# A change to a kernel

A Trainium2 kernel in Tile. Each change is traced through the code before it is run; then its result is given, and at the end why.

## The inputs

From the reference program:

~~~python
D_MODEL = 1024
BATCH = 1
SEQ = 512
DEPTH = 2
CONV_WIDTH = 512
CONV_KSIZE = 3
ATTN_HEADS = 8
HEAD_DIM = 64
ATTN_WIDTH = ATTN_HEADS * HEAD_DIM
IDX_HEADS = 8
IDX_DIM = 64
INDEX_TOPK = 256
Q_BLOCK = 128
ROPE_THETA = 10000.0
POOL_WINDOWS = (2, 4, 8, 16)
POOL_GROUPS = 4
POOL_WIDTH = 512
POOL_GROUP_DIM = POOL_WIDTH // POOL_GROUPS
N_BRANCHES = 3
RMS_EPS = 1e-6
IN_SPLITS = (CONV_WIDTH, CONV_WIDTH, CONV_WIDTH, CONV_WIDTH,
             ATTN_WIDTH, ATTN_WIDTH, ATTN_WIDTH, ATTN_WIDTH,
             IDX_HEADS * IDX_DIM, IDX_DIM, IDX_HEADS,
             POOL_WIDTH, POOL_WIDTH,
             N_BRANCHES * D_MODEL)
IN_WIDTH = 4 * CONV_WIDTH + 4 * ATTN_WIDTH + IDX_HEADS * IDX_DIM + IDX_DIM + IDX_HEADS + 2 * POOL_WIDTH + N_BRANCHES * D_MODEL
kernel_name = "hybrid_gated_conv_dsa_pool_trunk"
_drawn_inputs = setup_inputs
def setup_inputs(seed: int = 0) -> dict:
    key = jax.random.key(seed)
    ks = jax.random.split(key, 13)
    f32 = jnp.float32
    L = DEPTH
    return {
        "x": jax.random.normal(ks[0], (BATCH, SEQ, D_MODEL), f32),
        "norm_g": 1.0 + 0.1 * jax.random.normal(ks[1], (L, D_MODEL), f32),
        "w_in": jax.random.normal(ks[2], (L, D_MODEL, IN_WIDTH), f32) * D_MODEL ** -0.5,
        "conv_w": jax.random.normal(ks[3], (L, CONV_KSIZE, CONV_WIDTH), f32) * CONV_KSIZE ** -0.5,
        "w_out_conv": jax.random.normal(ks[4], (L, CONV_WIDTH, D_MODEL), f32) * CONV_WIDTH ** -0.5,
        "q_norm_g": 1.0 + 0.1 * jax.random.normal(ks[5], (L, HEAD_DIM), f32),
        "k_norm_g": 1.0 + 0.1 * jax.random.normal(ks[6], (L, HEAD_DIM), f32),
        "w_out_attn": jax.random.normal(ks[7], (L, ATTN_WIDTH, D_MODEL), f32) * ATTN_WIDTH ** -0.5,
        "pool_w": jax.random.normal(ks[8], (L, POOL_GROUPS, POOL_GROUP_DIM, POOL_GROUP_DIM), f32) * POOL_GROUP_DIM ** -0.5,
        "pool_scale": 1.0 + 0.1 * jax.random.normal(ks[9], (L, POOL_WIDTH), f32),
        "w_out_pool": jax.random.normal(ks[10], (L, POOL_WIDTH, D_MODEL), f32) * POOL_WIDTH ** -0.5,
        "w_o": jax.random.normal(ks[11], (L, D_MODEL, D_MODEL), f32) * D_MODEL ** -0.5,
    }
def setup_inputs(seed=0):
    import zlib
    import numpy as np
    out = dict(_drawn_inputs(seed))
    spreads = {}
    factors = {'q_norm_g': 6.33, 'k_norm_g': 7.092}
    for name, (base, spread) in spreads.items():
        noise = np.random.default_rng([zlib.crc32(name.encode()), seed]).standard_normal(out[name].shape)
        drawn = base * np.exp(spread * noise) if base else spread * noise
        out[name] = __import__('jax').numpy.asarray(drawn.astype(out[name].dtype))
    for name, factor in factors.items():
        out[name] = (out[name] * factor).astype(out[name].dtype)
    return out
~~~

## The kernel

This version passes the check below. Parts that the changes do not touch are left out, as marked.

~~~python
from collections import deque
import concourse.bass as bass
import concourse.tile as tile
from concourse import mybir
from concourse._compat import with_exitstack
F32 = mybir.dt.float32
F32R = mybir.dt.float32r
# ... lines 8 to 15 stand in the diff
KT = D // P
DEPTH = 2
# ... lines 18 to 61 stand in the diff
    dve, act, pe, gp = nc.vector, nc.scalar, nc.tensor, nc.gpsimd
    ct = cp.tile([P, C_END], F32, name="ct")
    vt = cp.tile([P, DEPTH, V_END], F32, name="vt")
    cos, sin = ct[:, C_COS:C_COS + S], ct[:, C_SIN:C_SIN + S]
    ident = ct[:, C_ID:C_ID + P]
    ones = ct[:, C_ONE:C_ONE + P]
    blk = ct[:, C_BLK:C_BLK + P]
    cau = ct[:, C_CAU:C_CAU + P]
    eps = ct[:, C_EPS:C_EPS + 1]
    uid = [0]
    def nm(s):
        uid[0] += 1
# ... lines 74 to 79 stand in the diff
        return pp.tile([P, S], F32, tag="pj", name=nm("pj"), bufs=4)
    def sc():
        return pp.tile([P, S], F32, tag="sc", name=nm("sc"), bufs=2)
    def pt():
        return pp.tile([P, 4, P], F32, tag="pt", name=nm("pt"), bufs=1)
# ... lines 85 to 101 stand in the diff
        i = state["used"]
        state["used"] += 1
        while state["next"] <= min(i + LOOK - 1, DEPTH * NCHUNK - 1):
# ... lines 105 to 124 stand in the diff
            dve.tensor_tensor(out=lo, in0=src, in1=hi.bitcast(F32), op=ALU.subtract)
        else:
            act.activation(hi, src, AF.Copy, scale=scale)
            dve.scalar_tensor_tensor(lo, src, scale, hi.bitcast(F32), op0=ALU.mult, op1=ALU.subtract)
    xh = {}
    def load_x(l, k, xt):
        g = vt[:, l, V_G + k:V_G + k + 1]
        hi = cp.tile([P, S], F32R, name=nm("xhi"), tag=f"xhi{k}")
        lo = cp.tile([P, S], F32R, name=nm("xlo"), tag=f"xlo{k}")
        split(hi, lo, xt, g)
        xh[k] = (hi, lo)
        sq = W()
        act.activation(sq, xt, AF.Square)
        if k == 0:
            xh["ss"] = cp.tile([P, S], F32, name=nm("ss"), tag="ss")
            gp.tensor_copy(xh["ss"], sq)
        else:
            gp.tensor_tensor(out=xh["ss"], in0=xh["ss"], in1=sq, op=ALU.add)
    def rsqrt(dst, ps, inv_n):
        s, y, h = W(), W(), W()
        act.activation(y, ps, AF.Abs_reciprocal_sqrt, bias=eps, scale=inv_n)
        dve.tensor_scalar(h, ps, -0.5 * inv_n, -0.5 * EPS, op0=ALU.mult, op1=ALU.add)
        dve.tensor_tensor(out=s, in0=y, in1=y, op=ALU.mult)
        dve.tensor_tensor(out=h, in0=h, in1=s, op=ALU.mult)
        dve.scalar_tensor_tensor(dst, h, 1.5, y, op0=ALU.add, op1=ALU.mult)
    xs = dp.tile([KT, P, S], F32, name="xs")
    load(vt, vecs)
    for k in range(KT):
        if k in (0, 2, 4):
            prep(state["next"])
            state["next"] += 1
        xt = W()
        load(xt, xT[k])
        load_x(0, k, xt)
    load(ct, cst)
    def project(src=lambda k: xh[k]):
        hi, lo = take()
        ps = pj()
        for k in range(KT):
            c = slice(k * P, (k + 1) * P)
            mm3(ps, hi[:, c], lo[:, c], *src(k), k == 0, k == KT - 1)
        return ps
    def wavefront(n, src, head):
        ws = [take() for _ in range(n)]
        pss = [pj() for _ in range(n)]
        ks = [[k for k in range(KT) if k != KT - 1], [KT - 1]]
        order = [(u, k) for k in range(KT) for u in range(n)] if head else [(u, k) for part in ks for u in range(n) for k in part]
        for u, k in order:
            c = slice(k * P, (k + 1) * P)
# ... lines 174 to 180 stand in the diff
        def rope(A, B, c, s, gA=None, gB=None):
            t = [W() for _ in range(4)]
            for i, (u, m, g) in enumerate(((A, c, gA), (B, s, gB), (B, c, gB), (A, s, gA))):
                if g is None:
                    dve.tensor_tensor(out=t[i], in0=u, in1=m, op=ALU.mult)
                else:
                    dve.scalar_tensor_tensor(t[i], u, g, m, op0=ALU.mult, op1=ALU.mult)
            dve.tensor_tensor(out=t[0], in0=t[0], in1=t[1], op=ALU.subtract)
            dve.tensor_tensor(out=t[2], in0=t[2], in1=t[3], op=ALU.add)
            return t[0], t[2]
# ... lines 191 to 197 stand in the diff
        def move(pairs):
            for d, u in pairs:
                load(d.bitcast(F32), u.bitcast(F32))
        def stack(A, B):
            st = big()
            hs = halves(A, B)
            move([(st[32 * r:32 * r + 32, j], hs[r % 2][32 * j:32 * j + 32, r // 2]) for j in range(4) for r in range(4)])
            return st
        iq = [stack(*rope(pa0, pb0, cos, sin))]
        rb = xh["ss"]
        ps_r = sc()
        mm(ps_r, ones, rb, True, True)
        rsqrt(rb, ps_r, 1.0 / D)
        rc, rs = W(), W()
        dve.tensor_tensor(out=rc, in0=rb, in1=cos, op=ALU.mult)
        dve.tensor_tensor(out=rs, in0=rb, in1=sin, op=ALU.mult)
        pa = project()
        tk = [W() for _ in range(4)]
        for i, (r0, m) in enumerate(((0, rc), (32, rs), (32, rc), (0, rs))):
            dve.tensor_tensor(out=tk[i][:32], in0=raw_ik[r0:r0 + 32], in1=m[r0:r0 + 32], op=ALU.mult)
        iwt = W()
        dve.tensor_tensor(out=iwt[64:72], in0=raw_ik[64:72], in1=rb[64:72], op=ALU.mult)
        dve.tensor_tensor(out=iwt[64:72], in0=iwt[64:72], in1=rb[64:72], op=ALU.mult)
        dve.tensor_tensor(out=tk[0][:32], in0=tk[0][:32], in1=tk[1][:32], op=ALU.subtract)
        dve.tensor_tensor(out=tk[2][:32], in0=tk[2][:32], in1=tk[3][:32], op=ALU.add)
        ik = big()
        a, b = halves(tk[0], tk[2], 32)
        move([(ik[q:q + 32, 0:2], w[:32]) for q, w in ((0, a), (32, b))] + [(ik[64:, 0:2], ik[:64, 0:2])])
        pb = project()
        iq.append(stack(*rope(pa, pb, cos, sin)))
        iw = cp.tile([P, 4, 8], F32, name=nm("iw"), tag="iw")
        rcol = cp.tile([P, 4], F32, name=nm("rcol"), tag="rcol")
        def columns():
            pw = pt()
            for t in range(1, 4):
                transpose(pw[:, t, :8], iwt[64:72, t * P:(t + 1) * P], 8)
            act.activation(iw[:, 1:], pw[:, 1:, :8], AF.Copy, scale=float(64 ** -0.5 * 8 ** -0.5))
            ptr = pt()
# ... lines 236 to 242 stand in the diff
                w = (b + 1) * P
                score = bias[b]
                for h in range(8):
                    ps = sc()
# ... lines 247 to 259 stand in the diff
                for _ in range(16):
# ... lines 261 to 282 stand in the diff
                for e, g in enumerate(gs):
                    d = d2 + e
                    py = pj()
                    for k in range(4):
# ... lines 287 to 310 stand in the diff
                b = wk.tile([P, S + 16], F32, name=nm("zz"), tag="z", bufs=3)
                lo = 2 * n - 1
                dve.tensor_tensor(out=b[:, lo:], in0=a[:, lo:], in1=a[:, lo - n:S + 16 - n], op=ALU.add)
                a = b
                n *= 2
            m = W()
            dve.scalar_tensor_tensor(m, a[:, 16:], 1.0 / win, u[:, 16:], op0=ALU.mult, op1=ALU.subtract)
# ... lines 318 to 324 stand in the diff
            def mix(i=i, mh=mh, ml=ml, th=th, yh=yh, yl=yl):
                pm = sc()
                c = slice(i * P, (i + 1) * P)
                mm(pm, pwh[:, c], mh, True, False)
                mm(pm, pwh[:, c], ml, False, False)
# ... lines 330 to 344 stand in the diff
            gp.tensor_tensor(out=s0, in0=s0, in1=s1, op=ALU.add)
            def rest():
                ps = sc()
                mm(ps, blk, s0, True, True)
                y = W()
                rsqrt(y, ps, 1.0 / 64)
                c, s = W(), W()
# ... lines 352 to 358 stand in the diff
                st = bp.tile([P, 2, 4, S], F32R, tag="k", name=nm("k"), bufs=1)
                hs = halves(A, B)
                move([(st[32 * r:32 * r + 32, :, j], hs[r][32 * j:32 * j + 32]) for j in range(4) for r in range(2)]
                     + [(st[64:], st[:64])])
                quad.extend([st[:, 0], st[:, 1]])
# ... lines 364 to 372 stand in the diff
            for k2 in range(2):
                k = 2 * c + k2
                w = slice(k2 * S, (k2 + 1) * S)
                for t in range(4):
                    ts = slice(t * P, (t + 1) * P)
                    mm3(vps[t], xh[k][0][:, ts], xh[k][1][:, ts], hi[:, w], lo[:, w], k == 0, k == KT - 1)
        vv = [big(), big()]
        vv = [vv[t // 2][:, 2 * (t % 2):2 * (t % 2) + 2, :].rearrange("p a (b c d) -> p (a b) c d", c=2, d=64) for t in range(4)]
        for t in range(4):
            r = rcol[:, t:t + 1]
            src = vps[t].rearrange("p (b d) -> p b d", d=64)
            act.activation(vv[t][:, :, 0, :], src, AF.Copy, scale=r)
            dve.scalar_tensor_tensor(vv[t][:, :, 1, :], src, r, vv[t][:, :, 0, :].bitcast(F32), op0=ALU.mult, op1=ALU.subtract)
        def attention(qd, q, khh, kll):
            pts, prs = {}, {}
            def scores(j, b):
                w = (b + 1) * P
                ps = sc()
# ... lines 391 to 397 stand in the diff
                zs = sm.tile([P, 1], F32, name=nm("zs"), tag="zs")
                act.activation(pr[:, :w], pr[:, :w], AF.Exp, bias=mn, scale=-1.0, accum_out=zs)
# ... lines 400 to 406 stand in the diff
                pr = prs.pop((j, b))
                pst = pt()
                for c in range(b + 1):
                    transpose(pst[:, c, :], pr[:, c * P:(c + 1) * P])
# ... lines 411 to 417 stand in the diff
                po = pv()
                for c in range(4):
                    o = po[:, c * P:]
                    rows = slice(4 * c, 3 * c + 4)
                    vs = vv[c][:, h].rearrange("p a b -> p (a b)")
# ... lines 423 to 467 stand in the diff
            dve.scalar_tensor_tensor(y, z[:, 15:15 + S], cw(1), y, op0=ALU.mult, op1=ALU.add)
# ... lines 469 to 484 stand in the diff
        mh = [big(), big()]
        ml = [big(), big()]
        merge(yh, yl, acc, False, (mh, ml))
        src = lambda k: (mh[k // 4][:, k % 4, :], ml[k // 4][:, k % 4, :])
        def residual(d, ps):
            xt = W()
            load(xt, xT[d] if l == 0 else xs[d])
            dve.tensor_tensor(out=xt, in0=ps, in1=xt, op=ALU.add)
            if l + 1 < DEPTH:
                load(xs[d], xt)
                load_x(l + 1, d, xt)
            else:
                load(outT[d], xt)
        for d, ps in enumerate(wavefront(2, src, False)):
# ... lines 499 to 504 stand in the diff
    off = np.concatenate([[0], np.cumsum(sizes)])
    cb, cc, cx, cg, q, k, v, ag, iq, ik, iw, pu, pg, mg = off[:14]
    r = np.arange
    def ab(base, qd):
        heads = [4 * qd + j for j in range(4)]
        a = np.concatenate([base + 64 * h + r(32) for h in heads])
        return [a, a + 32]
    t = [np.concatenate([ik + r(64), iw + r(8)])]
    t += ab(iq, 0) + ab(iq, 1)
    t += ["pw"]
    for i in range(4):
        t += [b + P * i + r(P) for b in (pu, pg)]
    t += ["gC"]
    t += ab(q, 0) + ab(k, 0)
    t += ["v"] * 4
    t += [ag + P * i + r(P) for i in range(4)]
    for i in range(4):
        if i == 3:
            t += ab(q, 1) + ab(k, 1)
        t += [b + P * i + r(P) for b in (cc, cx, cb, cg)]
    t += ["gA", "gB"]
    return t, v, mg
def _layout(x, norm_g, w_in, conv_w, w_out_conv, q_norm_g, k_norm_g, w_out_attn, pool_w, pool_scale, w_out_pool, w_o):
    import numpy as np
    tiles, v0, mg0 = _columns()
    wst = np.zeros((DEPTH, NCHUNK, P, 1024), np.float32)
    outs = {"gA": (0, w_out_conv), "gB": (1, w_out_attn), "gC": (2, w_out_pool)}
    for l in range(DEPTH):
        w = w_in[l].reshape(KT, P, -1).transpose(1, 0, 2)
        n = 0
        vc = 0
        for t in tiles:
            if isinstance(t, str) and t == "v":
                wst[l, n] = w[:, 2 * vc:2 * vc + 2, v0:v0 + S].reshape(P, 1024)
                vc += 1
                n += 1
            elif isinstance(t, str) and t == "pw":
                wst[l, n, :, :S] = pool_w[l].transpose(1, 0, 2).reshape(P, S)
                n += 1
            elif isinstance(t, str):
                br, wo = outs[t]
                wo = wo[l].reshape(4, P, KT, P).transpose(1, 2, 0, 3)
                for d in range(KT):
                    c = mg0 + br * D + d * P
                    wst[l, n] = w[:, :, c:c + P].reshape(P, 1024)
                    n += 1
                    if d % 2 == 1:
                        wst[l, n] = wo[:, d - 1:d + 1].reshape(P, 1024)
                        n += 1
            else:
                wst[l, n].reshape(P, KT, P)[:, :, :len(t)] = w[:, :, t]
                n += 1
        wo = w_o[l].reshape(KT, P, KT, P).transpose(1, 2, 0, 3)
        for d in range(KT):
            wst[l, n] = wo[:, d].reshape(P, 1024)
            n += 1
        assert n == NCHUNK
    vecs = np.zeros((P, DEPTH, V_END), np.float32)
    vecs[:, :, V_G:V_G + 8] = norm_g.reshape(DEPTH, KT, P).transpose(2, 0, 1)
    vecs[:, :, V_CW:V_CW + 12] = conv_w.reshape(DEPTH, 12, P).transpose(2, 0, 1)
    vecs[:, :, V_PS:V_PS + 4] = pool_scale.reshape(DEPTH, 4, P).transpose(2, 0, 1)
    f = np.arange(P) % 32
    for col, g in ((V_QG, q_norm_g), (V_KG, k_norm_g)):
        vecs[:, :, col] = g[:, f].T
        vecs[:, :, col + 1] = g[:, f + 32].T
    xT = np.ascontiguousarray(x[0].T.reshape(KT, P, S))
    return xT, wst, vecs
def _constants():
    import numpy as np
    c = np.zeros((P, C_END), np.float32)
    inv = (np.float32(1.0) / (np.float32(10000.0) ** (np.arange(0, 64, 2, dtype=np.float32) / np.float32(64)))).astype(np.float32)
    ang = (np.arange(S, dtype=np.float32)[:, None] * inv[None, :]).astype(np.float32)
    f = np.arange(P) % 32
    c[:, C_COS:C_COS + S] = np.cos(ang).astype(np.float32).T[f]
    c[:, C_SIN:C_SIN + S] = np.sin(ang).astype(np.float32).T[f]
    c[:, C_ID:C_ID + P] = np.eye(P)
    c[:, C_ONE:C_ONE + P] = 1.0
    i = np.arange(P)
    c[:, C_BLK:C_BLK + P] = (i[:, None] // 32) == (i[None, :] // 32)
    c[:, C_CAU:C_CAU + P] = np.where(i[None, :] > i[:, None], NEG, 0.0)
# ... lines 585 to 587 left out
def kernel(**inputs):
    import numpy as np
    import concourse.bacc as bacc
    from concourse.bass_utils import run_bass_kernel_spmd
    xT, wst, vecs = _layout(**{k: np.asarray(v) for k, v in inputs.items()})
    arrays = {"in_x": xT, "in_w": wst, "in_v": vecs, "in_c": _constants()}
    nc = bacc.Bacc("TRN2", target_bir_lowering=False, num_devices=1)
    args = [nc.dram_tensor(n, a.shape, mybir.dt.from_np(a.dtype), kind="ExternalInput").ap() for n, a in arrays.items()]
    args.append(nc.dram_tensor("out_x", (KT, P, S), F32, kind="ExternalOutput").ap())
# ... lines 597 to 600 left out
    return np.ascontiguousarray(got.reshape(D, S).T)[None]
~~~

## The check

Each version is built for the chip and then run in the instruction-level simulator with its race detector on. The run must end, and the outputs must be finite and agree with the reference within bounds. A version can fail by a data race, a semaphore race, a deadlock, NaN or inf, wrong values, a read of memory that it has not written, or a refusal by the build. The simulator fills memory that was never written with NaN and refuses most reads of bytes that still belong to an earlier tile. Tile gives a tile its slot at its first write; tiles of one tag take their slots in the order in which the code first writes them, while other ready work may be reordered; a deadlock over slots is found when the kernel is built.

## Change 1, to the kernel above

~~~diff
--- before.py
+++ after.py
@@ -8,8 +8,8 @@
 AF = mybir.ActivationFunctionType
 ALU = mybir.AluOpType
 PSUM = bass.MemoryType.PSUM
-VERBOSE = 1
 LAG = 3
+VERBOSE, PASSES = 0, 4
 P = 128
 S = 512
 D = 1024
@@ -18,44 +18,267 @@
 NCHUNK = 70 + 3 * 4 + 8
 EPS = 1e-6
 NEG = -1.0e30
-RATES = dict(pool=1.2, mergeC=3.0, qk=0.4, v=3.0, agate=2.0, conv=2.2, mergeA=3.0)
 C_COS, C_SIN, C_ID, C_ONE, C_BLK, C_CAU, C_INV, C_EPS, C_END = (
     0, 512, 1024, 1152, 1280, 1408, 1536, 1552, 1553)
 V_G, V_CW, V_PS, V_QG, V_KG, V_END = 0, 8, 20, 24, 26, 28
-class Background:
-    def __init__(self):
-        self.work, self.credit, self.late, self.ticks = deque(), 0.0, [], 0
-    def defer(self, ticks, fn):
-        self.late.append((self.ticks + ticks, fn))
-    def tick(self, credit):
-        self.ticks += 1
-        due = [f for t, f in self.late if t <= self.ticks]
-        self.late = [(t, f) for t, f in self.late if t > self.ticks]
-        for f in due:
-            f()
-        self.run(credit)
-    def add(self, pieces):
-        self.work.append(pieces)
-    def run(self, credit):
-        self.credit = min(self.credit, 0.0) + credit
-        while self.work and self.credit > 0:
-            try:
-                self.credit -= next(self.work[0])
-            except StopIteration:
-                self.work.popleft()
-    def drain(self):
-        if VERBOSE:
-            print("left", sum(sum(w) for w in list(self.work)) if self.work else 0, self.credit)
-        self.run(1e9)
-        self.credit = 0.0
+class Order:
+    LAT = 0.13
+    def __init__(self, tc):
+        self.tc, self.slot = tc, {}
+        self.start = len(tc.nc.cur_bb.bb.instructions)
+    def pool(self, pool, name, bufs):
+        order = self
+        class Pool:
+            def tile(self, shape, dtype, *, name, tag=None, bufs=bufs):
+                tile = pool.tile(shape, dtype, name=name, **({} if tag is None else dict(tag=tag, bufs=bufs)))
+                order.slot[tile.tensor.name if hasattr(tile, "tensor") else tile.name] = (name if tag is None else tag, bufs)
+                return tile
+        return Pool()
+    @staticmethod
+    def region(ap):
+        t, ap, off = ap.tensor, [list(x) for x in ap.ap], ap.offset
+        row = 1
+        for n in t.shape[1:]:
+            row *= n
+        if ap[0][0] != row:
+            return t.name, (0, 1 << 30), {0: None}
+        p, f = divmod(off, row)
+        mask = 1
+        for step, n in ap[1:]:
+            m = 0
+            for i in range(n):
+                m |= mask << (i * step)
+            mask = m
+        return t.name, (p, p + ap[0][1]), mask << f
+    def read(self):
+        ops, hist, memo = [], {}, {}
+        for inst in self.tc.nc.cur_bb.bb.instructions[self.start:]:
+            kind = type(inst).__name__
+            if kind == "BassTilePoolBoundary":
+                continue
+            i = len(ops)
+            deps, tiles = set(), []
+            acc = []
+            for aps, w in ((inst.ins, False), (inst.outs, True)):
+                for a in aps:
+                    if hasattr(a, "bass_ap"):
+                        b = a.bass_ap
+                        key = (b.tensor.name, b.offset, tuple(map(tuple, b.ap)))
+                        if key not in memo:
+                            memo[key] = self.region(b)
+                        acc.append((w,) + memo[key])
+            for w, name, (p0, p1), mask in acc:
+                tiles.append(name)
+                h = hist.setdefault(name, [])
+                for j, wj, q0, q1, m in h:
+                    if (w or wj) and p0 < q1 and q0 < p1 and (isinstance(m, dict) or isinstance(mask, dict) or m & mask):
+                        deps.add(j)
+            for w, name, (p0, p1), mask in acc:
+                h = hist[name]
+                if w and not isinstance(mask, dict):
+                    h[:] = [x for x in h if not (p0 <= x[2] and x[3] <= p1 and not isinstance(x[4], dict) and (x[4] | mask) == mask)]
+                h.append((i, w, p0, p1, mask))
+            deps.discard(i)
+            ops.append((inst, kind, deps, list(dict.fromkeys(tiles))))
+        return ops
+    def cost(self, inst, kind):
+        def size(a):
+            n = 1
+            for _, k in a.bass_ap.ap[1:]:
+                n *= k
+            return n
+        aps = [a for a in inst.ins if hasattr(a, "bass_ap")]
+        out = inst.outs[0]
+        n = size(out)
+        psum = any(a.bass_ap.tensor.name.split("_")[0] in ("pj", "sc", "pt", "pv") for a in aps)
+        wide = [a for a in aps if size(a) > 1]
+        extra = len(aps) > len(wide)
+        engine = str(inst.engine).split(".")[-1]
+        if kind == "InstMatmult":
+            f32 = str(aps[0].dtype).endswith("float32")
+            c = (0.000417 * n + 0.002) * ((4 if n > 128 else 2) if f32 else 1)
+            return max(c, 0.054), 0.0
+        if kind == "InstDMACopy":
+            b = n * out.bass_ap.ap[0][1] * 4
+            return 0.65, b / 360e3
+        if engine == "Activation":
+            return 0.093 - 0.042 * psum + 0.000833 * n + 0.093 * extra, 0.0
+        if engine == "Pool":
+            return (0.1 if kind == "InstMemset" else 0.1 + 0.0022 * n), 0.0
+        if kind in ("InstMax", "InstMatchReplace"):
+            return 0.069 + 0.00104 * max(size(a) for a in aps), 0.0
+        fast = kind == "InstTensorScalarPtr" and len(wide) == 1 and not psum
+        return 0.069 + 0.00104 * n * (0.5 if fast else 1) + 0.061 * extra, 0.0
+    def play(self, ops, costs, succ, prio, users):
+        import heapq
+        n = len(ops)
+        engines = sorted({o["e"] for o in ops})
+        left = [len(o["deps"]) for o in ops]
+        ready = [0.0] * n
+        begin, end = [None] * n, [None] * n
+        free = dict.fromkeys(engines, 0.0)
+        wait = {e: [] for e in engines}
+        avail = {e: [] for e in engines}
+        live, nexta, uses = {}, {}, {t: len(u) for t, u in users.items()}
+        last = dict.fromkeys(users, 0.0)
+        has = set()
+        dma, table = 0.0, None
+        order = {e: [] for e in engines}
+        for i in range(n):
+            if left[i] == 0:
+                heapq.heappush(wait[ops[i]["e"]], (0.0, i))
+        events = [0.0]
+        releases = []
+        done = 0
+        t = 0.0
+        why = [None] * n
+        lastrel = {}
+        while done < n:
+            if not events:
+                break
+            t = heapq.heappop(events)
+            while events and events[0] <= t + 1e-9:
+                heapq.heappop(events)
+            while releases and releases[0][0] <= t + 1e-9:
+                _, tag, by = heapq.heappop(releases)
+                live[tag] -= 1
+                lastrel[tag] = by
+            again = True
+            while again:
+                again = False
+                for e in engines:
+                    while wait[e] and wait[e][0][0] <= t + 1e-9:
+                        _, i = heapq.heappop(wait[e])
+                        heapq.heappush(avail[e], (prio[i], i))
+                    if free[e] > t + 1e-9 or not avail[e]:
+                        continue
+                    kept, pick = [], None
+                    while avail[e]:
+                        x = heapq.heappop(avail[e])
+                        i = x[1]
+                        ok = True
+                        need = {}
+                        for name, tag, seq, bufs in ops[i]["slots"]:
+                            if name in has:
+                                continue
+                            k = need.get(tag, 0)
+                            if nexta.get(tag, 0) + k != seq or live.get(tag, 0) + k >= bufs:
+                                ok = False
+                                break
+                            need[tag] = k + 1
+                        if ok:
+                            pick = i
+                            break
+                        kept.append(x)
+                    for x in kept:
+                        heapq.heappush(avail[e], x)
+                    if pick is None:
+                        continue
+                    i = pick
+                    again = True
+                    for name, tag, seq, bufs in ops[i]["slots"]:
+                        if name in has:
+                            continue
+                        has.add(name)
+                        if live.get(tag, 0) == bufs - 1 and tag in lastrel:
+                            why[i] = lastrel[tag]
+                        nexta[tag] = nexta.get(tag, 0) + 1
+                        live[tag] = live.get(tag, 0) + 1
+                    c, x = costs[i]
+                    if ops[i]["table"]:
+                        if table != ops[i]["table"]:
+                            c += 1.3
+                            table = ops[i]["table"]
+                    begin[i] = t
+                    free[e] = t + c
+                    if x:
+                        a = max(t + c + 0.65, dma)
+                        dma = a + x
+                        fin = dma + 0.2
+                    else:
+                        fin = t + c
+                    end[i] = fin
+                    order[e].append(i)
+                    done += 1
+                    heapq.heappush(events, free[e])
+                    for j in succ[i]:
+                        lat = 0.0 if (ops[j]["e"] == e == "PE") else self.LAT
+                        ready[j] = max(ready[j], fin + lat)
+                        left[j] -= 1
+                        if left[j] == 0:
+                            heapq.heappush(wait[ops[j]["e"]], (ready[j], j))
+                            heapq.heappush(events, max(ready[j], t))
+                    for name in ops[i]["tiles"]:
+                        if name in uses:
+                            uses[name] -= 1
+                            last[name] = max(last[name], fin)
+                            if uses[name] == 0:
+                                heapq.heappush(releases, (last[name] + self.LAT, self.slot[name][0], i))
+                                heapq.heappush(events, last[name] + self.LAT)
+        assert done == n, ("stuck", done, n, [(e, [ops[x[1]]["tiles"] for x in avail[e]][:3]) for e in engines])
+        return max(end), begin, end, order, why
+    def arrange(self, passes=PASSES):
+        raw = self.read()
+        ops, users, seqs, place = [], {}, {}, {}
+        for i, (inst, kind, deps, tiles) in enumerate(raw):
+            alloc = []
+            for name in tiles:
+                if name in self.slot:
+                    if name not in users:
+                        tag, bufs = self.slot[name]
+                        place[name] = tag, seqs.get(tag, 0), bufs
+                        seqs[tag] = seqs.get(tag, 0) + 1
+                    users.setdefault(name, []).append(i)
+                    alloc.append((name,) + place[name])
+            table = None
+            if kind == "InstActivation":
+                f = str(inst.func).split(".")[-1]
+                table = {"Exp": "exp", "Tanh": "exp", "Abs_reciprocal_sqrt": "rsqrt"}.get(f)
+            ops.append(dict(e=str(inst.engine).split(".")[-1], deps=deps, tiles=tiles, slots=alloc, table=table))
+        n = len(ops)
+        costs = [self.cost(inst, kind) for inst, kind, _, _ in raw]
+        succ = [[] for _ in range(n)]
+        for i, o in enumerate(ops):
+            for j in o["deps"]:
+                succ[j].append(i)
+        best = None
+        prio = list(range(n))
+        for k in range(passes):
+            total, begin, end, order, why = self.play(ops, costs, succ, prio, users)
+            if VERBOSE:
+                print("pass", k, total)
+            if best is None or total < best[0]:
+                best = (total, order)
+            need = [0.0] * n
+            t = 0.0
+            for i in order["PE"]:
+                need[i] = t
+                t += costs[i][0]
+            extra = {}
+            for i, w in enumerate(why):
+                if w is not None:
+                    extra.setdefault(w, []).append(i)
+            for i in sorted(range(n), key=lambda i: -begin[i]):
+                if ops[i]["e"] == "PE":
+                    continue
+                s = [need[j] for j in succ[i] + extra.get(i, [])]
+                c, x = costs[i]
+                need[i] = (min(s) if s else t) - c - (x + 0.85 if x else 0) - self.LAT
+            prio = [float(i) if ops[i]["e"] == "PE" else need[i] for i in range(n)]
+        for e, seq in best[1].items():
+            for a, b in zip(seq, seq[1:]):
+                self.tc.add_manual_dep(raw[b][0], raw[a][0].name,
+                                       mybir.DependencyInfo(mybir.DependencyClass.NoSync, mybir.DependencyReason.DATA),
+                                       reason="order")
 @with_exitstack
 def trunk(ctx, tc, xT, wst, vecs, cst, outT):
     nc = tc.nc
-    pool = lambda name, bufs, **kw: ctx.enter_context(tc.tile_pool(name=name, bufs=bufs, **kw))
+    order = Order(tc)
+    pool = lambda name, bufs, **kw: order.pool(ctx.enter_context(tc.tile_pool(name=name, bufs=bufs, **kw)), name, bufs)
     cp = pool("cp", 1)
     wp = pool("wp", 3)
     bp = pool("bp", 8)
-    wk = pool("wk", 9)
+    wk = pool("wk", 7)
     sm = pool("sm", 4)
     pp = pool("pp", 4, space=PSUM)
     dp = pool("dp", 1, space=bass.MemoryType.DRAM)
@@ -74,6 +297,8 @@
         return f"{s}_{uid[0]}"
     def W(dt=F32, n=S):
         return wk.tile([P, n], dt, tag="w", name=nm("w"))
+    def A():
+        return wk.tile([P, S], F32, tag="a", name=nm("a"), bufs=4)
     def big(dt=F32R):
         return bp.tile([P, 4, S], dt, tag="b", name=nm("b"))
     def pj():
@@ -85,17 +310,17 @@
     def pv():
         return pp.tile([P, S], F32, tag="pv", name=nm("pv"), bufs=1)
     def load(dst, src):
-        tc.keep_in_program_order(nc.sync.dma_start(dst, src))
+        nc.sync.dma_start(dst, src)
     wq = {}
     state = {"next": 0, "used": 0}
     LOOK = 3
     def prep(i):
         l, c = divmod(i, NCHUNK)
         raw = wp.tile([P, 1024], F32, tag="raw", name=nm("raw"), bufs=2)
-        (nc.sync if i < 3 else nc.scalar).dma_start(raw, wst[l, c])
+        nc.sync.dma_start(raw, wst[l, c])
         hi = wp.tile([P, 1024], F32R, tag="whi", name=nm("whi"), bufs=3)
+        lo = wp.tile([P, 1024], F32R, tag="wlo", name=nm("wlo"), bufs=3)
         act.activation(hi, raw, AF.Copy)
-        lo = wp.tile([P, 1024], F32R, tag="wlo", name=nm("wlo"), bufs=3)
         dve.tensor_tensor(out=lo, in0=raw, in1=hi.bitcast(F32), op=ALU.subtract)
         wq[i] = (hi, lo)
     def take():
@@ -105,20 +330,19 @@
             prep(state["next"])
             state["next"] += 1
         return wq.pop(i)
+    def evac(out, ps, by=None, scale=None):
+        if scale is None:
+            dve.tensor_tensor(out=out, in0=ps, in1=by, op=ALU.mult)
+        else:
+            dve.scalar_tensor_tensor(out, ps, scale, by, op0=ALU.mult, op1=ALU.mult)
     def mm(ps, lhs, rhs, start, stop):
-        tc.keep_in_program_order(pe.matmul(ps, lhs, rhs, start=start, stop=stop))
+        pe.matmul(ps, lhs, rhs, start=start, stop=stop)
     def transpose(out, src, n=P):
-        tc.keep_in_program_order(pe.transpose(out, src, ident if n == P else ident[64:64 + n, 64:64 + n]))
-    bg = Background()
-    rate = [0.0]
-    done = [0]
+        pe.transpose(out, src, ident if n == P else ident[64:64 + n, 64:64 + n])
     def mm3(ps, lh, ll, rh, rl, start, stop):
         mm(ps, lh, rh, start, False)
         mm(ps, lh, rl, False, False)
         mm(ps, ll, rh, False, stop)
-        done[0] += 1
-        if done[0] % 2 == 0:
-            bg.tick(rate[0] / 4)
     def split(hi, lo, src, scale=None):
         if scale is None:
             act.activation(hi, src, AF.Copy)
@@ -174,7 +398,6 @@
             mm3(pss[u], ws[u][0][:, c], ws[u][1][:, c], *src(k), k == 0, k == KT - 1)
         return pss
     for l in range(DEPTH):
-        rate[0] = 0.0
         ps_ik, pa0, pb0 = wavefront(3, lambda k: xh[k], l == 0)
         raw_ik = W()
         act.activation(raw_ik[:72], ps_ik[:72], AF.Copy)
@@ -191,7 +414,7 @@
         def halves(A, B, n=P):
             r = []
             for u in (A, B):
-                h = wk.tile([P, 2, S], F32R, tag="h", name=nm("h"), bufs=3)
+                h = wk.tile([P, 2, S], F32R, tag="h", name=nm("h"), bufs=2)
                 split(h[:n, 0], h[:n, 1], u[:n])
                 r.append(h)
             return r
@@ -236,7 +459,7 @@
             for t in range(4):
                 transpose(ptr[:, t, :], rb[:, t * P:(t + 1) * P])
             dve.tensor_copy(rcol, ptr[:, :, 0])
-        bg.defer(8, columns)
+        columns()
         bias = [cau] + [cp.tile([P, (b + 1) * P], F32, name=nm("score"), tag=f"score{b}") for b in range(1, 4)]
         def select():
             for b in range(1, 4):
@@ -247,13 +470,12 @@
                     lhs = iq[h // 4][:, h % 4, b * P:(b + 1) * P]
                     mm(ps[:, :w], lhs, ik[:, 0, :w], True, False)
                     mm(ps[:, :w], lhs, ik[:, 1, :w], False, True)
-                    rl = W()
+                    rl = A()
                     act.activation(rl[:, :w], ps[:, :w], AF.Relu)
                     if h == 0:
                         dve.tensor_scalar(score, rl[:, :w], iw[:, b, h:h + 1], 0.0, op0=ALU.mult, op1=ALU.add)
                     else:
                         dve.scalar_tensor_tensor(score, rl[:, :w], iw[:, b, h:h + 1], score, op0=ALU.mult, op1=ALU.add)
-                    yield 0.07 + 0.00104 * w
                 dve.scalar_tensor_tensor(score[:, b * P:], cau, 2.0e8, score[:, b * P:], op0=ALU.mult, op1=ALU.add)
             for b in range(1, 4):
                 score = bias[b]
@@ -261,22 +483,23 @@
                     m8 = sm.tile([P, 8], F32, name=nm("m8"), tag="m8")
                     dve.max(m8, score)
                     dve.match_replace(score, m8, score, -3.0e38)
-                    yield 0.14 + 0.00208 * P * (b + 1)
                 dve.tensor_scalar(score, score, -2.5e38, NEG, op0=ALU.is_gt, op1=ALU.mult)
-        def silu2(ps):
+        def silu2(ps, out=None):
             g = W()
-            dve.tensor_tensor(out=g, in0=ps, in1=rb, op=ALU.mult)
+            evac(g, ps, rb)
             th = W()
             act.activation(th, g, AF.Tanh, scale=0.5)
-            dve.scalar_tensor_tensor(th, th, 1.0, g, op0=ALU.add, op1=ALU.mult)
-            return th
+            if out is None:
+                out = th
+            dve.scalar_tensor_tensor(out, th, 1.0, g, op0=ALU.add, op1=ALU.mult)
+            return out
         def merge(yh, yl, acc, first, last):
             for d2 in range(0, KT, 2):
                 gs = []
                 for _ in range(2):
                     ps = project()
                     g = W()
-                    dve.tensor_tensor(out=g, in0=ps, in1=rb, op=ALU.mult)
+                    evac(g, ps, rb)
                     act.activation(g, g, AF.Tanh, scale=0.5)
                     gs.append(g)
                 hi, lo = take()
@@ -287,24 +510,21 @@
                         c = slice(e * S + k * P, e * S + (k + 1) * P)
                         mm3(py, hi[:, c], lo[:, c], yh[:, k, :], yl[:, k, :], k == 0, k == 3)
                     a = acc[d // 4][:, d % 4, :]
-                    if first:
-                        dve.scalar_tensor_tensor(a, g, 1.0, py, op0=ALU.add, op1=ALU.mult)
-                    else:
-                        dve.scalar_tensor_tensor(g, g, 1.0, py, op0=ALU.add, op1=ALU.mult)
+                    dve.scalar_tensor_tensor(a if first else g, g, 1.0, py, op0=ALU.add, op1=ALU.mult)
+                    if not first:
                         gp.tensor_tensor(out=a, in0=a, in1=g, op=ALU.add)
                     if last is not None:
                         split(last[0][d // 4][:, d % 4, :], last[1][d // 4][:, d % 4, :], a, 0.5)
-        rate[0] = RATES["pool"]
         pwh, pwl = take()
         yh, yl = big(), big()
         for i in range(4):
             win = 2 << i
             ps = project()
             if i == 1:
-                bg.add(select())
+                select()
             u = wk.tile([P, S + 16], F32, name=nm("z"), tag="z", bufs=3)
             gp.memset(u[:, :16], 0.0)
-            dve.tensor_tensor(out=u[:, 16:], in0=ps, in1=rb, op=ALU.mult)
+            evac(u[:, 16:], ps, rb)
             a = u
             n = 1
             while n < win:
@@ -318,7 +538,7 @@
             e = win - 1
             dve.tensor_tensor(out=m[:, :e], in0=a[:, 16:16 + e], in1=ct[:, C_INV:C_INV + e], op=ALU.mult)
             dve.tensor_tensor(out=m[:, :e], in0=m[:, :e], in1=u[:, 16:16 + e], op=ALU.subtract)
-            mh = wk.tile([P, 2, S], F32R, tag="h", name=nm("h"), bufs=3)
+            mh = wk.tile([P, 2, S], F32R, tag="h", name=nm("h"), bufs=2)
             mh, ml = mh[:, 0], mh[:, 1]
             split(mh, ml, m)
             th = silu2(project())
@@ -330,15 +550,14 @@
                 mm(pm, pwl[:, c], mh, False, True)
                 dve.scalar_tensor_tensor(th, pm, vt[:, l, V_PS + i:V_PS + i + 1], th, op0=ALU.mult, op1=ALU.mult)
                 split(yh[:, i, :], yl[:, i, :], th, 0.5)
-            bg.defer(3, mix)
-        rate[0] = RATES["mergeC"]
+            mix()
         acc = [big(F32), big(F32)]
         merge(yh, yl, acc, True, None)
         def normed(gcol, then):
             A, B = W(), W()
             for u in (A, B):
                 ps = project()
-                dve.tensor_tensor(out=u, in0=ps, in1=rb, op=ALU.mult)
+                evac(u, ps, rb)
             s0, s1 = W(), W()
             act.activation(s0, A, AF.Square)
             act.activation(s1, B, AF.Square)
@@ -352,7 +571,7 @@
                 dve.tensor_tensor(out=c, in0=y, in1=cos, op=ALU.mult)
                 dve.tensor_tensor(out=s, in0=y, in1=sin, op=ALU.mult)
                 then(*rope(A, B, c, s, gA=vt[:, l, gcol:gcol + 1], gB=vt[:, l, gcol + 1:gcol + 2]))
-            bg.defer(6, rest)
+            rest()
         def qk_quad():
             quad = []
             def keys(A, B):
@@ -364,9 +583,7 @@
             normed(V_QG, lambda A, B: quad.append(stack(A, B)))
             normed(V_KG, keys)
             return quad
-        rate[0] = RATES["qk"]
         quad = qk_quad()
-        rate[0] = RATES["v"]
         vps = [pj() for _ in range(4)]
         for c in range(4):
             hi, lo = take()
@@ -391,7 +608,7 @@
                 lhs = q[:, j, b * P:(b + 1) * P]
                 mm(ps[:, :w], lhs, khh[:, j, :w], True, False)
                 mm(ps[:, :w], lhs, kll[:, j, :w], False, True)
-                pr = prs[j, b] = W()
+                pr = prs[j, b] = A()
                 mn = sm.tile([P, 1], F32, name=nm("mn"), tag="mn")
                 dve.tensor_tensor_reduce(out=pr[:, :w], in0=ps[:, :w], in1=bias[b], scale=-0.125, scalar=3.0e38,
                                          op0=ALU.add, op1=ALU.min, accum_out=mn)
@@ -400,7 +617,6 @@
                 rz = sm.tile([P, 1], F32, name=nm("rz"), tag="rz")
                 dve.reciprocal(rz, zs)
                 act.activation(pr[:, :w], pr[:, :w], AF.Copy, scale=rz)
-                return 0.15 + 0.00104 * w
             def turn(j, b):
                 if b == 0:
                     pts[j] = [wk.tile([P, 13, P], F32R, name=nm("pth"), tag="ptr", bufs=2) for _ in range(2)]
@@ -411,7 +627,6 @@
                 dh, dl = (t[:, b:b + 3 * b + 1:3, :] for t in pts[j])
                 act.activation(dh, pst[:, :b + 1, :], AF.Copy)
                 dve.tensor_tensor(out=dl, in0=pst[:, :b + 1, :], in1=dh.bitcast(F32), op=ALU.subtract)
-                return 0.07 + 0.00104 * P * (b + 1)
             def values(j):
                 h = 4 * qd + j
                 pth, ptl = pts.pop(j)
@@ -423,45 +638,37 @@
                     mm(o, vs, pth[:, rows, :].rearrange("p a b -> p (a b)"), c == 0, False)
                     mm(o, vs, ptl[:, rows, :].rearrange("p a b -> p (a b)"), False, c == 3)
                 r0 = 64 * (h % 2)
-                t = W()
+                t = A()
                 act.activation(t[r0:r0 + 64], po[64 - r0:128 - r0], AF.Copy)
                 dve.tensor_tensor(out=t[r0:r0 + 64], in0=po[r0:r0 + 64], in1=t[r0:r0 + 64], op=ALU.add)
                 y = yb[r0:r0 + 64, h // 2, :]
                 dve.tensor_tensor(out=y, in0=t[r0:r0 + 64], in1=y, op=ALU.mult)
-                return 1.2
             blocks = [(j, b) for j in range(4) for b in range(4)]
             for n in range(16 + LAG + 1):
                 if n < 16:
-                    yield scores(*blocks[n])
+                    scores(*blocks[n])
                 if n > LAG and blocks[n - LAG - 1][1] == 3:
-                    yield values(blocks[n - LAG - 1][0])
+                    values(blocks[n - LAG - 1][0])
                 if LAG <= n < 16 + LAG:
-                    yield turn(*blocks[n - LAG])
+                    turn(*blocks[n - LAG])
         yb = big(F32)
-        rate[0] = RATES["agate"]
         for i in range(4):
             if i == 2:
-                bg.drain()
-                bg.add(attention(0, *quad))
+                attention(0, *quad)
             ps = project()
-            th = silu2(ps)
-            gp.tensor_copy(yb[:, i, :], th)
-        rate[0] = RATES["conv"]
+            silu2(ps, yb[:, i, :])
         yh, yl = big(), big()
         for i in range(4):
             if i == 3:
-                bg.drain()
-                rate[0] = RATES["qk"]
                 quad = qk_quad()
-                rate[0] = RATES["conv"]
             cw = lambda j: vt[:, l, V_CW + 4 * j + i:V_CW + 4 * j + i + 1]
             ps = project()
             z = wk.tile([P, S + 16], F32, name=nm("z"), tag="z", bufs=3)
             gp.memset(z[:, 14:16], 0.0)
-            dve.tensor_tensor(out=z[:, 16:], in0=ps, in1=rb, op=ALU.mult)
+            evac(z[:, 16:], ps, rb)
             ps = project()
             t = W()
-            dve.tensor_tensor(out=t, in0=ps, in1=rb, op=ALU.mult)
+            evac(t, ps, rb)
             dve.tensor_tensor(out=z[:, 16:], in0=z[:, 16:], in1=t, op=ALU.mult)
             y = W()
             dve.tensor_scalar_mul(y, z[:, 14:14 + S], cw(0))
@@ -469,16 +676,13 @@
             dve.scalar_tensor_tensor(y, z[:, 16:16 + S], cw(2), y, op0=ALU.mult, op1=ALU.add)
             ps = project()
             t = W()
-            dve.tensor_tensor(out=t, in0=ps, in1=rb, op=ALU.mult)
+            evac(t, ps, rb)
             dve.tensor_tensor(out=y, in0=y, in1=t, op=ALU.mult)
             th = silu2(project())
             dve.tensor_tensor(out=y, in0=y, in1=th, op=ALU.mult)
             split(yh[:, i, :], yl[:, i, :], y, 0.5)
-        bg.defer(10, lambda l=l, quad=quad, attention=attention: bg.add(attention(1, *quad)))
-        rate[0] = RATES["mergeA"]
+        attention(1, *quad)
         merge(yh, yl, acc, False, None)
-        bg.drain()
-        rate[0] = 0.0
         yh, yl = big(), big()
         for i in range(4):
             split(yh[:, i, :], yl[:, i, :], yb[:, i, :], 0.5)
@@ -499,6 +703,7 @@
             residual(d, ps)
         for d in range(2, KT):
             residual(d, project(src))
+    order.arrange()
 def _columns():
     import numpy as np
     sizes = (512,) * 9 + (64, 8, 512, 512, 3072)
~~~

### Trace

1. Hunks in order.
- Constants: `VERBOSE, PASSES = 0, 4`; `RATES` removed.
- `Background` replaced by `Order`: records tags, simulates a schedule, chains each engine with NoSync `add_manual_dep` edges.
- Pools wrapped; `wk` bufs 9 to 7 (tag "w").
- New `A()`, tag "a", bufs 4.
- `load`, `mm`, `transpose` lose `keep_in_program_order`; weight DMAs all on sync; `lo` created before the activation.
- `evac` helper, same DVE multiply.
- Tag "h" bufs 3 to 2, in `halves` and the pool loop.
- `columns`, `select`, `mix`, `rest`, `attention` run inline.
- `rl`, `pr`, `t` move to tag "a".
- `silu2` can write `yb` directly; `merge` folds two branches.
- `order.arrange()` at the end.

2. Space. One "w" slot is 2 KiB per partition: minus 4 KiB. Tag "h" is 4 KiB a slot: minus 4 KiB. Tag "a" adds 8 KiB. Net zero. PSUM stays at 4+2+1+1 = 8 banks.

3. Tag "w" with 7 slots. A tile needs a slot at its first write, in code order; does an eighth live tile ever arise?
- Layer opening: `raw_ik` stays live until the `tk` multiplies (1). `rope` takes 4 (5); t[1], t[3] free after the subtract and add, t[0], t[2] after `halves`. `rsqrt` needs 3 (4) and frees them. `rc`, `rs` (3), `tk[0..3]` (7). `rc` is last read at i=2, `rs` at i=3. Then `iwt` finds a slot: raw_ik, four tk, iwt = 6. The second `rope` meets iwt plus 4. Peak 7.
- `normed`: A, B, s0, s1 (4). s1 frees at the Pool add. `y = W()` is first written by the last line of `rsqrt`. s0 frees at `mm(ps, blk, s0, ...)`. Live: A, B, y', h, s (5); s is last read by the multiply into h, before y takes its slot; the three temporaries free. `c`, `s` give A, B, y, c, s (5); y frees. In `rope`: A, B, c, s, t0, t1, t2 = 7. B is read for t1 and t2, c for t0 and t2, so both free once t2 completes, and t3 takes one. Peak 7; in code order that leaves no slot for another live "w" tile.
- First `qk_quad`: follows `merge`, whose `gs` are consumed. `iwt` is consumed by the inline `columns()`.
- Second `qk_quad`, conv i=3: `t`, `y`, `th` of i=2 end at `split(yh[:, i, :], ...)`, with no dependence on later "w" tiles. `pr` and `t` of attention are now on "a". The count closes at 7.
- Layer 1's `raw_ik` follows `residual`, whose xt and sq free on earlier work.

4. Tag "h" with 2 slots. `halves` takes both; they free when `move` completes, and `move` needs its destination: a `big()` tile or, in `keys`, the tag "k" tile. In the pool loop `mh` i=0 frees at `mix`, inline, before i=2 asks for a slot. Nothing holds three.

5. Tag "a" with 4 slots, LAG = 3. n=0..2: pr0..pr2. n=3: pr3 (4 live), `turn(0)` frees pr0. n=4: pr4, turn frees pr1. n=7: before `scores`, pr4, pr5, pr6 are live; pr7 makes 4. Then `values(0)` writes `t = A()`, a fifth request. Which tile frees? pr4, read by `turn(blocks[4])` = (1,0). That turn's transposes read `pr` and write `pst` (tag pt, one slot); pr4 is released when they complete. pt is free once `turn(0,3)` has evacuated into pts[0], already allocated. So the transpose of (1,0) needs neither `t` nor pts[1]. On PE the order is values matmuls into `po`, then that transpose; `po` needs only pts[0] and pv, free. The transpose runs, pr4 frees, `t` is written. pr4 itself is finished by ACT `Copy` with `rz`, which must precede `t`'s activation in the ACT chain; `play` skips ops whose slot is unavailable (`live.get(tag, 0) + k >= bufs`), so it does.
The evacuation of (1,0) needs two "ptr" slots, freed by the values matmuls alone. n=8: pr5, pr6, pr7, t live; t frees after its two DVE ops, which need `yb` allocated. n=15 repeats n=7. n=19: only `t` and nothing else. No cycle.

6. `attention(0)` inline at i==2: does it read `yb` before it is written? h = 0..3 gives `h // 2` = 0, 1, written by `silu2(ps, yb[:, i, :])` at i = 0, 1. `attention(1)` uses columns 2, 3, written before the conv loop. `bias[1..3]` come from `select()` at pool i==1, after `columns()` wrote `iw[:, 1:]`; `rcol` likewise precedes the `vv` scaling. `rl[:, :w]` is written before each read.

7. Tag "b", 8 slots. iq0, ik, iq1, yh, yl (5); the first three free after select's matmuls. acc 2, q, vv 2, yb = 6 with yh, yl gone; conv yh, yl = 8. q0 frees after `attention(0)`, so q1 fits. After `attention(1)`, q1 and vv free; new yh, yl, mh 2, ml 2, acc 2 with yb: the old pair frees after the merge, yb after the four splits, leaving acc 2, yh, yl, mh 2, ml 2 = 8. Tag "k" (1 slot) frees after `attention(0)`, traced earlier.

8. Dropping `keep_in_program_order` on PE. Is each accumulation group kept in order? `read` makes writes to overlapping regions depend on each other. In `values`, c=0 writes all of `po` with start; later `po[:, c * P:]` overlap it and each other, so they chain. `prio` for PE is `float(i)` after pass 0 and `i` in pass 0. Interleaved groups sit in different tiles, hence different banks; the Trainium skill, "PSUM — Partial Sum Buffer", limits the clearing by `first_mm` to the output's bank. Transposes into `pt` slices do not accumulate.

9. DMA ordering. `load(xs[d], xt)` and the later read of `xs[d]` go through a pool tile whose dependencies Tile tracks; the NoSync edges add to those and remove none. In `move`, `(ik[64:, 0:2], ik[:64, 0:2])` reads what two earlier DMAs wrote, tracked on the tile. For DRAM patterns with `ap[0][0] != row`, `region` returns a whole-tensor dict, the conservative case.

10. Can the chains deadlock? Each chain is the start order of a simulated run that respects data dependencies, per-tag sequence (`nexta ... != seq`) and slot counts. `seqs` number tiles by first use, which is the first write. The greedy pick could stick at `assert done == n`; with per-tag order enforced and steps 3 to 7 showing release paths that need only earlier tiles or independent work, no stuck state appears. Dependencies that Tile holds and `Order` omits, such as same-bank serialisation of ACT and DVE reading `po` or `pst`: in `turn` DVE reads `dh`, in `values` it reads `t`, so both follow the ACT read already. In `rsqrt`, ACT and DVE both read `ps` with no data edge; the ACT op comes first in code, and it needs only the matmul and slot y, which precedes h in sequence, so the added edge agrees with the simulated order. `ptr` has one reader. The argument order of `add_manual_dep` (later instruction, earlier name) has no printed counterpart to check against.

11. Values. `merge` and `evac` emit the same instructions as before. `silu2` writing fp32 `yb` on DVE from two SBUF inputs starting at partition 0 is legal and drops one Pool copy.

12. Weighing. No unwritten read, space growth or value change was found. The riskiest places are the zero-slack counts: t3 in `rope` on "w", closed by B and c ending at t2, and `t = A()` in `values`, closed by `transpose(pst[:, c, :], pr[...])` releasing pr4. The residual risk is a build-time deadlock from a mismatch between `play` and Tile's allocator. The forecast is a pass.

Verdict before the run: it passes the check (chance of passing: 62 in 100).

### Result

The version passed the check.

## Why change 1 passed

A near version deadlocked:

~~~text
DeadlockException: Deadlock detected!
Tile whi_102_451 (needed by I-453, InstActivation from kernel.py::317) is waiting for a slot of tag 'whi' of pool 'wp' (bufs=3); all of that tag's slots are held by whi_67_309, whi_79_363, whi_97_443.
Tile raw_116_535 (needed by I-536, InstDMACopy from kernel.py::314) is waiting for a slot of tag 'raw' of pool 'wp' (bufs=2); all of that tag's slots are held by raw_101_449, raw_109_492.
If the tiles on a line above must be live at the same time, raise bufs= for their tag or give some of them another tag.
  line 796, in kernel: with tile.TileContext(nc) as tc:
~~~

From that version to this one (the hunks that bear on the fault; one other is left out):

~~~diff
--- before.py
+++ after.py
@@ -122,5 +122,5 @@
         live, nexta, uses = {}, {}, {t: len(u) for t, u in users.items()}
         last = dict.fromkeys(users, 0.0)
-        held = {}
+        has = set()
         dma, table = 0.0, None
         order = {e: [] for e in engines}
@@ -159,5 +159,7 @@
                         ok = True
                         need = {}
-                        for tag, seq, bufs in ops[i]["alloc"]:
+                        for name, tag, seq, bufs in ops[i]["slots"]:
+                            if name in has:
+                                continue
                             k = need.get(tag, 0)
                             if nexta.get(tag, 0) + k != seq or live.get(tag, 0) + k >= bufs:
@@ -175,5 +177,8 @@
                     i = pick
                     again = True
-                    for tag, seq, bufs in ops[i]["alloc"]:
+                    for name, tag, seq, bufs in ops[i]["slots"]:
+                        if name in has:
+                            continue
+                        has.add(name)
                         if live.get(tag, 0) == bufs - 1 and tag in lastrel:
                             why[i] = lastrel[tag]
@@ -215,5 +220,5 @@
     def arrange(self, passes=PASSES):
         raw = self.read()
-        ops, users, seqs = [], {}, {}
+        ops, users, seqs, place = [], {}, {}, {}
         for i, (inst, kind, deps, tiles) in enumerate(raw):
             alloc = []
@@ -222,12 +227,13 @@
                     if name not in users:
                         tag, bufs = self.slot[name]
-                        alloc.append((tag, seqs.get(tag, 0), bufs))
+                        place[name] = tag, seqs.get(tag, 0), bufs
                         seqs[tag] = seqs.get(tag, 0) + 1
                     users.setdefault(name, []).append(i)
+                    alloc.append((name,) + place[name])
             table = None
             if kind == "InstActivation":
                 f = str(inst.func).split(".")[-1]
                 table = {"Exp": "exp", "Tanh": "exp", "Abs_reciprocal_sqrt": "rsqrt"}.get(f)
-            ops.append(dict(e=str(inst.engine).split(".")[-1], deps=deps, tiles=tiles, alloc=alloc, table=table))
+            ops.append(dict(e=str(inst.engine).split(".")[-1], deps=deps, tiles=tiles, slots=alloc, table=table))
         n = len(ops)
         costs = [self.cost(inst, kind) for inst, kind, _, _ in raw]
~~~

`arrange` turns a simulated start order into NoSync chains per engine. By the check's stated rule, a tile gets its slot at its first write and tiles of one tag are first written in code order, so no chained instruction may touch a tile ahead of its slot.

The weak place is a tile written in disjoint slices, since `read` draws no edge between those writers. `alloc.append((name,) + place[name])` now runs for every user, and `play` skips the test only `if name in has`. In the near version only the first traced user carried `alloc`.

The likely pair is in `columns()`, tag "pt", `bufs=1`. `transpose(ptr[:, t, :], rb[...])` for t = 1..3 needs only `rb` and `ident`, while the `pw` transposes wait for `iwt`. Unchecked, they can enter the PE chain before `pw`, which must take the slot first. Here `nexta.get(tag, 0) + k != seq` holds them back.

The message does not name this pair. Counting `nm` calls makes whi_67_309, whi_79_363 and whi_97_443 chunks 5, 6 and 7 (`pwh` and the first two pool projections) and whi_102_451 chunk 8. Chunk 4 was released and chunk 6 was not, which places the stall near `columns()`. The "raw" wait follows from "whi". Chip: not run.

The trace in hindsight. Step 10 decided it: the chains respect sequence and slot counts. It never asked whether every writer of a tile is tested, so it missed `has` and `place`. Step 8 met the "pt" slices and checked only accumulation, and step 12 ranked "w" and "a" as riskiest. Tags "whi" and "raw" were not counted.

Step 3 is false in "`raw_ik` stays live until the `tk` multiplies": its last read is the first `iwt` multiply, as that step's later count of 6 assumes. The peak of 7 stands.

Step 10 left the `add_manual_dep` argument order open and judged the `assert` without running `play`. The pass shows that the assert held and that the edges form no cycle.

To carry over. When a change fixes per-engine order from its own model of Tile's slots, check that every instruction touching a pooled tile is held until that tile has its slot in tag order. Start with tiles written in disjoint slices under a tag with one slot.
